# A change to a kernel

A Trainium2 kernel in raw Bass. Each change is traced through the code before it is run; then its result is given, and at the end why.

## The inputs

From the reference program:

~~~python
D_MODEL = 1024
BATCH = 1
SEQ = 256
DEPTH = 2
N_BRANCH = 4
BRANCH_WIDTH = 256
Q_BLOCK = 128
EPS = 1e-6
NEG_BIG = -1e30
DSA_HEADS = 4
DSA_HEAD_DIM = 64
DSA_Q_LATENT = 128
DSA_KV_LATENT = 128
IDX_HEADS = 8
IDX_DIM = 32
TOPK_MAX = 256
RWKV_HEADS = 4
RWKV_HEAD_DIM = 64
RWKV_LORA_W = 64
RWKV_LORA_A = 64
RWKV_LORA_G = 128
RWKV_GN_EPS = 64e-5
MLSTM_HEADS = 4
MLSTM_QK_DIM = 32
MLSTM_V_DIM = 64
MLSTM_CHUNK = 64
CONV_WIDTH = 4
GATE_SOFTCAP = 15.0
FOX_HEADS = 4
FOX_HEAD_DIM = 64
D_FF_DENSE = 2816
N_EXPERTS = 8
TOP_K_EXPERTS = 2
D_FF_EXPERT = 3584
N_DENSE_LAYERS = (DEPTH + 1) // 2
N_MOE_LAYERS = DEPTH // 2
DSA_SPLITS = (DSA_Q_LATENT, DSA_KV_LATENT, IDX_DIM, IDX_HEADS)
RWKV_WIDTH = RWKV_HEADS * RWKV_HEAD_DIM
RWKV_SPLITS = (RWKV_WIDTH, RWKV_WIDTH, RWKV_WIDTH, RWKV_LORA_W, RWKV_LORA_A, RWKV_LORA_G)
FOX_SPLITS = (FOX_HEADS * FOX_HEAD_DIM,) * 3 + (FOX_HEADS,)
GATE_SPLITS = (D_MODEL,) * N_BRANCH
D_IN = sum(GROUP_SPLITS)
~~~

The reference program's inputs, by name, type and shape:

~~~text
x: float32 [1, 256, 1024]
norm_mix_g: float32 [2, 1024]
w_in: float32 [2, 1024, 6964]
dsa_g_cq: float32 [2, 128]
dsa_g_ckv: float32 [2, 128]
dsa_g_kidx: float32 [2, 32]
dsa_w_uq: float32 [2, 128, 4, 128]
dsa_w_qidx: float32 [2, 128, 8, 32]
dsa_w_uv: float32 [2, 4, 128, 64]
rwkv_mu: float32 [2, 1024]
rwkv_w0: float32 [2, 256]
rwkv_w_up: float32 [2, 64, 256]
rwkv_a0: float32 [2, 256]
rwkv_a_up: float32 [2, 64, 256]
rwkv_g_up: float32 [2, 128, 256]
rwkv_k_k: float32 [2, 256]
rwkv_k_a: float32 [2, 256]
rwkv_r_k: float32 [2, 4, 64]
rwkv_ln_g: float32 [2, 256]
rwkv_ln_b: float32 [2, 256]
mlstm_conv_w: float32 [2, 4, 256]
mlstm_conv_b: float32 [2, 256]
mlstm_b_i: float32 [2, 4]
mlstm_b_f: float32 [2, 4]
mlstm_norm_g: float32 [2, 256]
fox_b_f: float32 [2, 4]
w_branch: float32 [2, 4, 256, 1024]
w_out: float32 [2, 1024, 1024]
norm_ffn_g: float32 [2, 1024]
ffn_w1: float32 [1, 1024, 2816]
ffn_w3: float32 [1, 1024, 2816]
ffn_w2: float32 [1, 2816, 1024]
moe_router: float32 [1, 1024, 8]
moe_w1: float32 [1, 8, 1024, 3584]
moe_w3: float32 [1, 8, 1024, 3584]
moe_w2: float32 [1, 8, 3584, 1024]
final_norm_g: float32 [1024]
~~~

## The kernel

This version passes the check below. Parts that the changes do not touch are left out, as marked.

~~~python
import numpy as np
import concourse.bass as bass
import concourse.mybir as mybir
F32 = mybir.dt.float32
F32R = mybir.dt.float32r
ALU = mybir.AluOpType
ACT = mybir.ActivationFunctionType
AX = mybir.AxisListType
P = 128
D = 1024
T = 256
TT = T // P
KC = D // P
# ... lines 14 to 48 left out
    out, before = [], dict(zip(groups[1:], groups))
    after = {g: h for h, g in before.items()}
# ... lines 51 to 111 left out
EXP_GROUPS = FF_EXPERT // 512
# ... lines 113 to 126 left out
HOLD = 96
# ... lines 128 to 130 left out
OVER_PLACE = list(range(EXPERTS)) + [p for p in range(EXPERTS) if PLACE_MOST[p] > PLACE_HOLDS[p] + HOLD]
OVER_FROM = PLACE_HOLDS + [PLACE_HOLDS[p] + HOLD for p in OVER_PLACE[EXPERTS:]]
assert all(PLACE_MOST[p] <= f + HOLD for p, f in list(zip(OVER_PLACE, OVER_FROM))[EXPERTS:])
OVERS = len(OVER_PLACE)
UP, DOWN = "up", "down"
TURNS = []
# ... lines 137 to 155 left out
PAIR_UPS = 2 * EXP_GROUPS
# ... lines 157 to 185 left out
    at, out = 0, {}
# ... lines 187 to 190 left out
CONST, N_CONST = _columns([("ident", 128), ("pair_ones", 128), ("pair_mean", 128), ("negtri", 128), ("masks", 256),
                           ("level", 384), ("ident64", 64), ("reset", 256), ("ones", 256), ("before", 128),
                           ("iota", 256), ("pick", 8), ("key", 8), ("place_rank", 8), ("holds", 8), ("over_from", OVERS), ("eps", 1), ("gn_eps", 1), ("one", 1)])
SMALL, N_SMALL = _columns([("w_uq", 512), ("w_qidx", 256), ("w_uv", 256), ("wa_up", 256), ("g_up", 256), ("router", 64),
# ... lines 195 to 201 left out
        at, n = CONST[name]
# ... lines 203 to 228 left out
def build(nc, x_in, stream, small_in, row_in, const_in, final_in, out):
    sems = {}
    def sem(name):
        if name not in sems:
            sems[name] = nc.alloc_semaphore(name)
        return sems[name]
# ... lines 235 to 237 left out
    xn = sb("xn", [P, TT, D])
# ... lines 239 to 242 left out
    place_i = nc.alloc_sbuf_tensor("place_i", [P, EXPERTS + OVERS], mybir.dt.int32)
# ... lines 244 to 247 left out
    def place(name, shape, dtype):
        n = int(np.prod(shape[1:]))
        t = nc.alloc_sbuf_tensor_at(name, shape, dtype, offset=slab_at + 4 * placed[0])
        placed[0] += -(-n // 8) * 8
        assert placed[0] <= SLAB, (name, placed[0], SLAB)
        return t
    def both(name, shape):
        at = placed[0]
        plain = place(name, shape, F32)
        placed[0] = at
        return plain, place(name + "_r", shape, F32R)
    const, const_r = both("consts", [P, N_CONST])
# ... lines 260 to 262 left out
    high_a = place("high_a", [P, HIGH_MIX, PIECE], F32R)
    placed_hT = placed[0]
    hT_h = place("hT_h", [P, KC, T], F32R)
    hT_l = place("hT_l", [P, KC, T], F32R)
    arena_at = placed[0]
    ARENA = SLAB - arena_at
    arena, arena_r = both("arena", [P, ARENA])
    placed[0] = placed_hT
    hT = place("hT", [P, KC, T], F32)
    placed[0] = arena_at
    high_dense = place("high_dense", [P, HIGH_DENSE - HIGH_MIX, PIECE], F32R)
    denseT_h = place("denseT_h", [P, DENSE_BLOCKS, T], F32R)
    denseT_l = place("denseT_l", [P, DENSE_BLOCKS, T], F32R)
    dsil = place("dsil", [P, 4, T], F32)
    placed[0] = placed_high
    placed[0] += HIGH_MIX * PIECE
    hsel = place("hsel", [P, KC, HOLD], F32)
    hsel_n = place("hsel_n", [P, KC, P // 2], F32)
    actT = place("actT", [P, EXP_BLOCKS, HOLD], F32)
    assert placed[0] <= arena_at
    placed[0] = arena_at
    pairs_high = place("pairs_high", [P, PAIRS - PAIRS_LOW, 2 * PIECE], F32)
# ... lines 285 to 290 stand in the diff
        return pairs_low[:, i, :] if i < PAIRS_LOW else pairs_high[:, i - PAIRS_LOW, :]
    def raw(n):
        if n < FIRST_EXPERT:
            return ring_a[:, ring_slot(n), :]
        at = (n - FIRST_EXPERT) % 2 * PIECE
# ... lines 296 to 303 left out
    pb = [nc.alloc_psum_tensor(f"bank{i}", [P, 512], F32) for i in range(8)]
    ROUNDED = ("negtri", "pick", "ident")
    def c_(name):
        at, n = CONST[name]
        return const_r[:, at:at + n].bitcast(F32) if name in ROUNDED else const[:, at:at + n]
    def exact(name):
        at, n = CONST[name]
        return const_r[:, at:at + n]
    def s_(l, name):
        at, n = SMALL[name]
        return small[:, at:at + n]
    def r_(l, name):
        at, n = ROW[name]
        return row[:, at:at + n]
    top = [0]
    def area(*shape):
        n = int(np.prod(shape))
        a = arena[:, top[0]:top[0] + n]
        top[0] += n
        assert top[0] <= ARENA, top[0]
        if len(shape) == 2:
            a = a.rearrange("p (a b) -> p a b", a=shape[0])
        if len(shape) == 3:
            a = a.rearrange("p (a b c) -> p a b c", a=shape[0], b=shape[1])
        if len(shape) == 4:
            a = a.rearrange("p (a b c d) -> p a b c d", a=shape[0], b=shape[1], c=shape[2])
        return a
# ... lines 331 to 355 left out
    score_r = arena_r[:, top[0]:top[0] + TT * T].rearrange("p (a b) -> p a b", a=TT)
# ... lines 357 to 362 left out
    attn_top = top[0]
    top[0] = shared
# ... lines 365 to 384 left out
    bon = area(2, T)
    Ys, Yc, Yq, gain = Wf, t0, cml, k2
    rwkv_top = top[0]
    top[0] = max(attn_top, rwkv_top)
    mtmp = area(512)
# ... lines 390 to 399 stand in the diff
    rtmp = area(TT, 64)
    over = area(8)
    of_expert = area(8, EXPERTS)
    of_place = area(8, EXPERTS + OVERS + 1)
    sits = area(EXPERTS, EXPERTS)
    placing = yexp[:, 0:512].rearrange("p (q a e) -> p q a e", q=8, a=EXPERTS)
    outranks = yexp[:, 512:512 + EXPERTS * EXPERTS].rearrange("p (a e) -> p a e", a=EXPERTS)
    key, ranked = over[:, 0:8], rtmp[:, 0, 0:8]
    assert top[0] <= ARENA
    assert [SMALL[w][0] for w in ("w_uq", "w_qidx", "w_uv")] == [0, 512, 768] and SMALL["w_uv"][1] == 256
    final_g = small[:, 0:D]
# ... lines 411 to 424 left out
        before = l * len(EP_IN_BANK[b]) + EP_NO[name]
# ... lines 426 to 429 left out
    CHUNKS = (slice(0, 64), slice(64, 128))
    HEADS = [(h, h // 2, slice(64 * (h % 2), 64 * (h % 2) + 64)) for h in range(4)]
    def tsl(tt):
        return slice(tt * P, tt * P + P)
# ... lines 434 to 436 left out
    def _(sp):
        sp.dma_start(x[:, :, :], x_in.rearrange("b (t p) d -> p (b t) d", p=P)).then_inc(sem("x_in"), 16)
        sp.dma_start(const[:, :], const_in).then_inc(sem("const_in"), 16)
        def load(n, before, i=None, step=0):
            src = stream[n] if i is None else stream[bass.ds(i * step + n, 1)].rearrange("a p n -> (a p) n")
            if before is not None:
                sp.wait_ge(sem("piece_used"), before + 1 if i is None else i * step + (before + 1))
# ... lines 444 to 447 left out
        sp.dma_start(row[:, :], row_in[0:1, :].broadcast_to([P, N_ROW])).then_inc(sem("row0_in"), 16)
# ... lines 449 to 456 left out
        def load_pair(p, j, n, before, e=None):
            if before is not None:
                sp.wait_ge(sem("piece_used"), before + 2 if e is None else e * EXP_PIECES + (before + 2))
# ... lines 460 to 495 left out
        for tt in range(TT):
            sp.wait_ge(sem("out_ready"), tt + 1)
            sp.dma_start(out.rearrange("b (t p) d -> p (b t) d", p=P)[:, tt, :], xn[:, tt, :]).then_inc(sem("out_stored"), 16)
        sp.wait_ge(sem("out_stored"), 16 * TT)
    @block.tensor
    def _(pe):
        mm = nc.tensor.matmul
# ... lines 503 to 507 left out
                ins.then_inc(sem("piece_used"), pend[0])
# ... lines 509 to 522 left out
        def hparts(k, cols=slice(0, T)):
            return hT_h[:, k, cols], hT_l[:, k, cols]
        def fm_part(o, n0, kk, at, width, first=True, last=True):
# ... lines 526 to 530 left out
        def tm_part(o, n0, kk, tt, at=0, width=512, first=True, last=True):
# ... lines 532 to 559 left out
                ins.then_inc(sem("piece_used"), 1)
# ... lines 561 to 707 left out
        def ml_qk(l):
            pe.wait_ge(sem("conv_done"), l + 1)
            for h in range(4):
                ep = f"mQ{h}"
                begin(pe, l, ep)
                hs = slice(32 * h, 32 * h + 32)
# ... lines 714 to 982 left out
        def dense():
            drained(pe, 0, "norm_ffn1")
            for g in range(DENSE_GROUPS):
                base = 0 if g % 2 else 4
                blocks = range(4 * g, min(4 * g + 4, DENSE_BLOCKS))
                for w in range(2):
                    n0 = FIRST_DENSE + 4 * g + 2 * w
                    for b in blocks:
                        if w == 0 and b >= 8:
                            pe.wait_ge(sem("dense_mul"), b - 7)
                        for k in range(KC):
# ... lines 994 to 998 left out
                            first, last = parts(pb[base + b % 4][:, w * T:w * T + T], wparts(n0 + k // 4, k % 4, 512, slice(c, c + P)),
                                                (hT_h[:, k, :], hT_l[:, k, :]), k == 0, k == KC - 1)
                            if b == blocks[-1] and k == 4:
                                first.then_inc(sem("piece_used"), 1)
# ... lines 1003 to 1005 left out
            for c in range(DENSE_BLOCKS // 2):
# ... lines 1007 to 1011 left out
                for tt in range(TT):
                    for k in range(2):
                        b = 2 * c + k
                        for half in range(2):
                            _, last = parts(pb[4 + 2 * tt + half][:, :], (denseT_h[:, b, tsl(tt)], denseT_l[:, b, tsl(tt)]),
                                            wparts(n, k, D, slice(half * 512, half * 512 + 512)), b == 0, b == DENSE_BLOCKS - 1)
# ... lines 1018 to 1026 left out
        def route():
            drained(pe, 1, "norm_ffn1")
            drained(pe, 1, "norm_ffn3")
            for tt in range(TT):
                for k in range(KC):
                    ins = mm(pb[4][:, tt * 8:tt * 8 + 8], hT[:, k, tsl(tt)], s_(1, "router")[:, k * 8:k * 8 + 8], start=k == 0, stop=k == KC - 1)
# ... lines 1033 to 1041 left out
        def gather(tag, wide, bank0, chosen):
            width = HOLD if wide else P // 2
            here = 4 if wide else KC
            for k in range(KC):
                at = k % here * width
                for tt in range(TT):
                    ins = mm(pb[bank0 + k // here][:, at:at + width], xn[:, tt, k * P:k * P + P], chosen[:, tt, :],
                             start=tt == 0, stop=tt == 1)
                if k % here == here - 1:
                    ins.then_inc(sem(tag + "gathered"), 1)
        def turn_weights(tag, bank_, at, chosen):
            width = chosen.shape[2]
            for tt in range(TT):
# ... lines 1055 to 1064 stand in the diff
                    for q in range(4):
                        ins = smm(pb[bank0 + r // 2][32 * q:32 * q + 32, 256 * (r % 2):256 * (r % 2) + 256],
                                  lhsT[:, 32 * r:32 * r + 32], rhs[:, 256 * q:256 * q + 256], first and r % 2 == 0, last and r != 0)
            else:
                for half in range(2):
                    ins = smm(pb[bank0][64 * half:64 * half + 64, :], lhsT, rhs[:, 512 * half:512 * half + 512], first, last)
            return ins
        def up(tag, n0, wide, bank0, e=None):
            chosen = hsel if wide else hsel_n
            for c in range(KC):
# ... lines 1075 to 1077 left out
                ins = side_by_side(bank0, chosen[:, c, :], raw(n).rearrange("p (k n) -> p k n", k=2)[:, c % 2, :],
                                   wide, c == 0, c == KC - 1)
                if c == KC - 1:
# ... lines 1081 to 1083 left out
                    ins.then_inc(sem("piece_used"), 1)
# ... lines 1085 to 1099 left out
                    ins.then_inc(sem("piece_used"), 1)
# ... lines 1101 to 1104 left out
                ins.then_inc(sem("piece_used"), 1)
        def scatter_pair(p, tt):
            for half in range(2):
                if tt == 1:
                    pe.wait_ge(sem("main_added"), p * 4 + half + 1)
# ... lines 1110 to 1125 stand in the diff
            last_up = max(t for t, turn_ in enumerate(TURNS[p]) if turn_[0] == UP)
            for t, (kind, wide, g) in enumerate(TURNS[p]):
                n0, u = FIRST_EXPERT + TURN_AT[p][t], TURN_UP[p][t]
# ... lines 1129 to 1134 stand in the diff
                    if u >= 2:
                        pe.wait_ge(sem("main_act"), u - 1)
                    up("main_", n0, wide, 2 * (u % 2))
                else:
                    if g == 0 and wide and p:
                        pe.wait_ge(sem("main_added"), 4 * p)
                    if g == 0 and not wide and p:
                        pe.wait_ge(sem("main_yexp_n"), p)
                    done = 1 + [(k, w, j) for _, (k, w, j) in enumerate(TURNS[p]) if k == UP].index((UP, wide, g)) + p * PAIR_UPS
                    pe.wait_ge(sem("main_actT"), done)
                    down("main_", n0, wide, g)
                if t and TURNS[p][t - 1][0] == UP:
# ... lines 1147 to 1150 left out
                    turn("main_", TURNS[p][t - 1][1], before % 2)
# ... lines 1152 to 1155 left out
                if t == last_up + 1 and p + 1 < len(TURNS):
                    gather_pair(p + 1)
        def over_gather():
            gather("over_", True, 2, pick)
            turn_weights("over_", 7, 0, pickg)
# ... lines 1161 to 1163 left out
                    pe.wait_ge(sem("over_added"), s * 4 + (half + 1))
                scatter_wide(half, tt, True).then_inc(sem("over_scattered"), 1)
        def over_turn(k, g):
            pe.wait_ge(sem("over_act"), k * EXP_GROUPS + (g + 1))
            if g >= 1:
# ... lines 1169 to 1176 stand in the diff
                if g >= 2:
                    pe.wait_ge(sem("over_act"), e * EXP_GROUPS + (g - 1))
                up("over_", PIECES + 4 * g, True, 2 * (g % 2), e)
                if g:
                    over_turn(e, g - 1)
                if g < TT:
                    if g == 0:
                        over_yexp(e)
                    over_scatter(e, g)
            pe.wait_ge(sem("over_pick"), e + 2)
            pe.wait_ge(sem("over_pickT"), e + 1)
# ... lines 1188 to 1190 left out
            for g in range(EXP_GROUPS):
                pe.wait_ge(sem("over_actT"), e * EXP_GROUPS + (g + 1))
                down("over_", PIECES + 4 * EXP_GROUPS + 2 * g, True, g, e)
# ... lines 1194 to 1197 left out
        for p in range(len(TURNS)):
            experts_pair(p)
        yexp_ready(len(TURNS) - 1)
        for tt in range(TT):
            scatter_pair(len(TURNS) - 1, tt)
        pe.wait_ge(sem("over_known"), 1)
        more = pe.value_load(over_i[0:1, 0:1], min_val=0, max_val=1)
        with pe.If(more > 0):
# ... lines 1206 to 1208 left out
            for half in range(2):
                ins = mm(pb[4 + half][:, :], yexp[:, 0:P], yexp[:, 0:512], start=True, stop=True)
            ins.then_inc(sem("over_down"), 1)
            pend[0] = 1
            with pe.Fori(0, OVERS) as e:
                over_expert(e)
            pend[0] = 0
            over_yexp(OVERS)
# ... lines 1217 to 1219 left out
    def _(act_e):
        a = nc.scalar.activation
        done = [0]
        def link(ins):
            done[0] += 1
            ins.then_inc(sem("act_chain"), 1)
            act_e.wait_ge(sem("act_chain"), done[0])
        def split_hi(n, used=None):
            act_e.wait_ge(piece_in(n), 16 * RING_USES[n])
            if used is not None:
                act_e.wait_ge(sem("piece_used"), used + 1)
            a(high(n), raw(n), ACT.Copy).then_inc(sem("split_hi"), 1)
        def norm_stats(l, j):
            for tt in range(TT):
# ... lines 1234 to 1240 left out
                a(stat[:, 2 + tt:3 + tt], stat[:, tt:tt + 1], ACT.Sqrt, bias=c_("eps"), scale=1.0 / D).then_inc(sem("norm_std"), 1)
# ... lines 1242 to 1266 left out
        def evac_probsT(l, eps):
            for i, ep in enumerate(eps):
                full(act_e, l, ep)
                a(probsT[:, 4 * i:4 * i + 4, :].rearrange("p a b -> p (a b)"), bank(ep)[:, :], ACT.Copy).then_inc(freed(ep), 1)
        def step_act(l, s):
# ... lines 1272 to 1286 left out
            elif s == "z_ml":
                full(act_e, l, s + "a")
                a(conv_in[:, :, 3:], bank2(s + "a"), ACT.Copy).then_inc(freed(s + "a"), 1)
            elif s == "z_lat":
                full(act_e, l, s + "a")
                a(z_lat[:, 0, :], bank(s + "a")[:, :], ACT.Copy).then_inc(freed(s + "a"), 1)
            elif s == "z_mvo":
                full(act_e, l, s + "a")
                a(z_mvo[:, 0, :], bank(s + "a")[:, :], ACT.Copy).then_inc(freed(s + "a"), 1)
            elif s == "z_fox":
                full(act_e, l, s + "a")
                a(foxq, bank2(s + "a"), ACT.Copy, scale=64 ** -0.5).then_inc(freed(s + "a"), 1)
            elif s == "z_rw0":
                full(act_e, l, s + "a")
                a(Zr[:, 0:2, 1:], bank2(s + "a"), ACT.Copy).then_inc(freed(s + "a"), 1)
            elif s == "z_rw1":
                full(act_e, l, s + "a")
                a(Zr[:, 4:6, 1:], bank2(s + "a"), ACT.Copy).then_inc(freed(s + "a"), 1)
# ... lines 1305 to 1316 left out
            elif s == "ds_tr":
                full(act_e, l, "dT")
                a(latT, bank2("dT"), ACT.Copy).then_inc(freed("dT"), 1)
            elif s == "ds_q":
                for i in range(2):
                    full(act_e, l, f"dQ{i}")
                    a(dsq[:, 2 * i:2 * i + 2, :], bank2(f"dQ{i}"), ACT.Copy, scale=P ** -0.5).then_inc(freed(f"dQ{i}"), 1)
# ... lines 1324 to 1337 left out
            elif s == "ds_O":
                for i in range(2):
                    full(act_e, l, f"dO{i}")
                    a(dsO[:, 2 * i:2 * i + 2, :], bank2(f"dO{i}"), ACT.Copy).then_inc(freed(f"dO{i}"), 1)
# ... lines 1342 to 1344 left out
            elif s == "ml_gate":
# ... lines 1346 to 1349 left out
                a(g_tmp[0:96, :], g_exp[0:96, :], ACT.Ln, bias=const[0:96, CONST["one"][0]:CONST["one"][0] + 1]).then_inc(sem("gates_ln"), 1)
# ... lines 1351 to 1378 left out
            elif s == "rw_lora":
# ... lines 1380 to 1390 left out
                a(gout, bank2("rG"), ACT.Copy).then_inc(freed("rG"), 1)
# ... lines 1392 to 1396 left out
            elif s == "rw_tr":
                for ep, dst in (("rtV", Vtm), ("rtA", Atm), ("rtB", Btm), ("rtK", Ktm)):
                    full(act_e, l, ep)
                    a(dst.rearrange("p a b -> p (a b)"), bank(ep)[:, :], ACT.Copy).then_inc(freed(ep), 1)
            elif s == "rw_x0":
                for i in range(2):
                    full(act_e, l, f"rX0_{i}")
                    a(Xd[:, 4 * i:4 * i + 4, :].rearrange("p a b -> p (a b)"), bank(f"rX0_{i}")[:, 0:256], ACT.Copy).then_inc(freed(f"rX0_{i}"), 1)
            elif s[:4] == "rw_m" and s[4:].isdigit():
                j = int(s[4])
                for i in range(2):
                    full(act_e, l, f"rZ{j}_{i}")
                    a(Zd[:, 4 * i:4 * i + 4, :].rearrange("p a b -> p (a b)"), bank(f"rZ{j}_{i}")[:, 0:256], ACT.Copy).then_inc(freed(f"rZ{j}_{i}"), 1)
            elif s == "rw_app":
                full(act_e, l, "rLkV")
                a(ALV[:, :, 64:128], bank("rLkV")[:, :].rearrange("p (q v) -> p q v", q=8), ACT.Copy).then_inc(freed("rLkV"), 1)
                for i in range(2):
                    full(act_e, l, f"rXA{i}")
                    a(XALV[:, 4 * i:4 * i + 4, :].rearrange("p a b -> p (a b)"), bank(f"rXA{i}")[:, :], ACT.Copy).then_inc(freed(f"rXA{i}"), 1)
            elif s == "rw_Y":
                full(act_e, l, "rY")
                a(Ys.rearrange("p a b -> p (a b)"), bank("rY")[:, :], ACT.Copy).then_inc(freed("rY"), 1)
# ... lines 1419 to 1426 left out
        for l in range(LAYERS):
# ... lines 1428 to 1437 left out
            if l == 0:
# ... lines 1439 to 1444 left out
                def dense_high(g):
                    for b in range(4 * g, min(4 * g + 4, DENSE_BLOCKS)):
                        act_e.wait_ge(sem("dense_mul"), b + 1)
                        a(denseT_h[:, b, :], dsil[:, b % 4, :], ACT.Copy).then_inc(sem("dense_high"), 1)
# ... lines 1449 to 1458 left out
        def sides(at, wide, w):
            cols = pb[at][:, :].rearrange("p (a w n) -> p a w n", a=2, w=2)[:, :, w, :]
            return [(slice(0, 256), cols)] + ([(slice(256, 384), pb[at + 1][:, w * P:w * P + P].unsqueeze(1))] if wide else [])
        def silu(tag, wide, i):
            for to, cols in sides(2 * i, wide, 0):
                ins = a(sil[:, i, to].rearrange("p (a n) -> p a n", n=P), cols, ACT.Silu)
            ins.then_inc(sem(tag + "silu"), 1)
        def turned(tag, wide, g):
            if wide:
                a(actT[:, 4 * g:4 * g + 4, :].rearrange("p b (r n) -> p r b n", r=THIRDS),
                  pb[6][:, 0:P * THIRDS].rearrange("p (r b n) -> p r b n", r=THIRDS, b=4), ACT.Copy).then_inc(sem(tag + "actT"), 1)
            else:
                a(actT_n[:, 4 * g:4 * g + 4, :], pb[6][:, 0:256].rearrange("p (b n) -> p b n", b=4), ACT.Copy).then_inc(sem(tag + "actT"), 1)
        def yexp_more(tag, s):
            act_e.wait_ge(sem(tag + "down"), s + 1)
            for r in range(THIRDS):
                for q in range(2, 4):
                    ins = a(yexp[32 * r:32 * r + 32, 256 * q:256 * q + 256],
                            pb[4 + r // 2][32 * q:32 * q + 32, 256 * (r % 2):256 * (r % 2) + 256], ACT.Copy)
# ... lines 1478 to 1489 stand in the diff
                    act_e.wait_ge(sem("main_up"), u + 1)
                    if u >= 2:
                        act_e.wait_ge(sem("main_act"), u - 1)
                    silu("main_", wide, u % 2)
                if t and pair[t - 1][0] == UP:
                    act_e.wait_ge(sem("main_turned"), TURN_UP[p][t - 1] + 1)
                    turned("main_", pair[t - 1][1], pair[t - 1][2])
# ... lines 1497 to 1509 stand in the diff
                        if g >= 2:
                            act_e.wait_ge(sem("over_act"), e * EXP_GROUPS + (g - 1))
                        silu("over_", True, g % 2)
                    if g >= 1:
                        act_e.wait_ge(sem("over_turned"), e * EXP_GROUPS + g)
                        turned("over_", True, g - 1)
# ... lines 1516 to 1523 stand in the diff
            a(stat[:, 2 + tt:3 + tt], stat[:, tt:tt + 1], ACT.Sqrt, bias=c_("eps"), scale=1.0 / D).then_inc(sem("norm_std"), 1)
    @block.vector
    def _(ve):
        v = nc.vector
        done = [0]
        def link(ins):
            done[0] += 1
            ins.then_inc(sem("vec_chain"), 1)
            ve.wait_ge(sem("vec_chain"), done[0])
        def tt_(o, i0, i1, op):
            return v.tensor_tensor(o, i0, i1, op)
# ... lines 1535 to 1538 left out
        def split_lo(n):
            ve.wait_ge(sem("split_hi"), SPLIT_NO[n])
            tt_(low(n), raw(n), high(n).bitcast(F32), ALU.subtract).then_inc(sem("split_lo"), 1)
        def norm_rows(j):
            for tt in range(TT):
                ve.wait_ge(sem("norm_std"), 2 * j + tt + 1)
                link(v.reciprocal(stat[:, 4 + tt:5 + tt], stat[:, 2 + tt:3 + tt]))
                ts(xn[:, tt, :], x[:, tt, :], stat[:, 4 + tt:5 + tt], ALU.mult).then_inc(sem("normed"), 1)
        def evac_hT_low(l, step, gains, before):
            for b in range(4):
                for kk in range(2):
# ... lines 1550 to 1553 left out
                    if gains is None:
                        ins = tt_(hT_l[:, k, :], pb[b][:, kk * T:kk * T + T], hi, ALU.subtract)
                    else:
                        ins = stt(hT_l[:, k, :], pb[b][:, kk * T:kk * T + T], gains[:, k:k + 1], hi, ALU.mult, ALU.subtract)
# ... lines 1558 to 1568 left out
        def row_max(l, eps, max_sem, nmax):
            for i, ep in enumerate(eps):
                tt = i // 2
                full(ve, l, ep)
                first = 2 * (i % 2) if ep[0] == "d" else i % 2
# ... lines 1574 to 1585 left out
        def step_vec(l, s):
# ... lines 1587 to 1665 left out
            elif s == "ml_gate":
# ... lines 1667 to 1680 left out
                tt_(g_keys[96:128, :], g_key[fx, :], g_keys[fx, :].bitcast(F32), ALU.subtract).then_inc(sem("gate_sums"), 1)
# ... lines 1682 to 1729 left out
            elif s == "ml_D":
# ... lines 1731 to 1738 left out
                tt_(stat[:, 88:96], stat[:, 80:88], bank("mPos")[:, 0:8], ALU.subtract).then_inc(freed("mPos"), 1)
# ... lines 1740 to 1754 left out
            elif s == "ml_N":
                full(ve, l, "mN")
                tt_(cell.rearrange("p t (h d) -> p (t h) d", h=4), bank2("mN", 64),
                    stat[:, 100:108].unsqueeze(2).broadcast_to([P, 8, 64]), ALU.mult).then_inc(freed("mN"), 1)
# ... lines 1759 to 1793 left out
            elif s == "rw_fm":
# ... lines 1795 to 1799 left out
                tt_(cml, cum, lw, ALU.subtract).then_inc(sem("rw_cum"), 1)
# ... lines 1801 to 1817 left out
            elif s == "rw_prod":
# ... lines 1819 to 1830 left out
                tt_(XT, XT, c_("ident64").unsqueeze(1).broadcast_to([P, 8, 64]), ALU.add).then_inc(sem("rw_xt0"), 1)
# ... lines 1832 to 1845 left out
            elif s == "rw_state":
                full(ve, l, "rRp")
                tt_(RpT, bank2("rRp"), AR[:, :, 1, :], ALU.add).then_inc(freed("rRp"), 1)
                for c in range(2):
                    full(ve, l, f"rP{c}")
                    tt_(PT[:, c, :, :, :].rearrange("p a b c -> p (a b) c"), bank(f"rP{c}")[:, 0:256].rearrange("p (a b) -> p a b", b=64),
                        c_("ident64").unsqueeze(1).broadcast_to([P, 4, 64]), ALU.add).then_inc(freed(f"rP{c}"), 1)
# ... lines 1853 to 1873 left out
            elif s == "rw_gn":
                full(ve, l, "rMean")
                drained(ve, l, "rY")
                tt_(Yc, Ys, bank2("rMean"), ALU.subtract).then_inc(freed("rMean"), 1)
# ... lines 1878 to 1884 left out
            elif s[:2] == "br" or s[:4] == "sum:":
                bi = int(s[-1 if s[:2] == "br" else -3])
                for half in [0] if s[:4] == "sum:" else range(f"sum:br{bi}:0" in SCHEDULE, 2):
                    for tt, ep in ((0, f"br{bi}{half}a"), (1, f"br{bi}{half}b")):
                        cols = slice(half * 512, half * 512 + 512)
# ... lines 1890 to 1892 left out
                        if bi == 0:
                            tt_(xn[:, tt, cols], bank(ep)[:, :], g, ALU.mult).then_inc(freed(ep), 1)
# ... lines 1895 to 1903 left out
            elif s[:3] == "out":
                half = int(s[3])
                for tt, ep in ((0, s + "a"), (1, s + "b")):
                    cols = slice(half * 512, half * 512 + 512)
                    full(ve, l, ep)
                    tt_(x[:, tt, cols], x[:, tt, cols], bank(ep)[:, :], ALU.add).then_inc(freed(ep), 1)
# ... lines 1910 to 1916 left out
        for l in range(LAYERS):
# ... lines 1918 to 1924 left out
            if l == 0:
# ... lines 1926 to 1930 left out
                def dense_low(g):
                    for b in range(4 * g, min(4 * g + 4, DENSE_BLOCKS)):
                        ve.wait_ge(sem("dense_high"), b + 1)
                        tt_(denseT_l[:, b, :], dsil[:, b % 4, :], denseT_h[:, b, :].bitcast(F32), ALU.subtract).then_inc(sem("dense_act"), 1)
# ... lines 1935 to 1942 left out
                for tt in range(TT):
                    ve.wait_ge(sem("dense_down"), tt + 1)
                    for half in range(2):
                        cols = slice(half * 512, half * 512 + 512)
# ... lines 1947 to 1956 left out
        for tt in range(TT):
# ... lines 1958 to 1968 left out
        for tt in range(TT):
# ... lines 1970 to 1977 left out
        for tt in range(TT):
            ins = tt_(rtmp[:, tt, 0:8], took[:, tt, 0:8], rtmp[:, tt, 56:64], ALU.subtract)
        link(ins)
        for tt in range(TT):
            ins = ts(weight[:, tt, 0:8], rtmp[:, tt, 0:8], rtmp[:, tt, 37:38], ALU.mult)
        link(ins)
        for tt in range(TT):
# ... lines 1985 to 1988 left out
        def places():
# ... lines 1990 to 1996 left out
            link(tt_(outranks, key.unsqueeze(1).broadcast_to([P, EXPERTS, EXPERTS]),
                     key.unsqueeze(2).broadcast_to([P, EXPERTS, EXPERTS]), ALU.is_gt))
            link(v.reduce_sum(ranked, outranks, AX.X))
            link(tt_(sits, ranked.unsqueeze(1).broadcast_to([P, EXPERTS, EXPERTS]),
                     c_("place_rank").unsqueeze(2).broadcast_to([P, EXPERTS, EXPERTS]), ALU.is_equal))
            link(tt_(placing, of_expert.unsqueeze(2).broadcast_to([P, 8, EXPERTS, EXPERTS]),
                     sits.unsqueeze(1).broadcast_to([P, 8, EXPERTS, EXPERTS]), ALU.mult))
            link(v.reduce_sum(of_place[:, :, 0:EXPERTS], placing, AX.X))
            v.tensor_copy(place_i[:, 0:EXPERTS], of_place[:, 6, 0:EXPERTS]).then_inc(sem("placed"), 1)
            link(tt_(key, of_place[:, 7, 0:EXPERTS], c_("holds"), ALU.subtract))
# ... lines 2007 to 2009 left out
        g_ffn = s_(1, "g_ffn")
        def overs():
            link(v.tensor_copy(of_place[:, :, EXPERTS:2 * EXPERTS], of_place[:, :, 0:EXPERTS]))
            for i in range(EXPERTS, OVERS):
                at = EXPERTS + i
                ins = v.tensor_copy(of_place[:, :, at:at + 1], of_place[:, :, OVER_PLACE[i]:OVER_PLACE[i] + 1])
            if OVERS > EXPERTS:
                link(ins)
            v.tensor_copy(place_i[:, EXPERTS:EXPERTS + OVERS], of_place[:, 6, EXPERTS:EXPERTS + OVERS]).then_inc(sem("over_placed"), 1)
            link(tt_(of_place[:, 0:2, EXPERTS:EXPERTS + OVERS], of_place[:, 0:2, EXPERTS:EXPERTS + OVERS],
                     c_("over_from").unsqueeze(1).broadcast_to([P, TT, OVERS]), ALU.subtract))
        def choose(wide, at):
            iota = c_("iota")[:, 0:HOLD if wide else 64]
            for tt in range(TT):
                ranks, tooks, weights = (of_place[:, q + tt, at] for q in (0, 2, 4))
                ts((pick if wide else pick_n)[:, tt, :], iota, ranks, ALU.is_equal, tooks, ALU.mult)
                if wide:
                    ins = ts(pickg[:, tt, :], iota, ranks, ALU.is_equal, weights, ALU.mult)
                else:
                    ins = ts(pickg_n[:, tt, :].rearrange("p (a b) -> p a b", a=2), iota.unsqueeze(1).broadcast_to([P, 2, 64]),
                             ranks, ALU.is_equal, weights, ALU.mult)
            return ins
        def hsel_wide(tag, bank0):
            for b in range(2):
                ins = tt_(hsel[:, 4 * b:4 * b + 4, :], pb[bank0 + b][:, 0:4 * HOLD].rearrange("p (a b) -> p a b", a=4),
# ... lines 2035 to 2045 stand in the diff
                for q in range(2):
                    ins = v.tensor_copy(yexp[32 * r:32 * r + 32, 256 * q:256 * q + 256],
                                        pb[4 + r // 2][32 * q:32 * q + 32, 256 * (r % 2):256 * (r % 2) + 256])
            ins.then_inc(sem(tag + "yexp"), 1)
        def yexp_pair(p):
# ... lines 2051 to 2056 stand in the diff
                ve.wait_ge(sem(tag + "scattered"), s * 4 + (2 * tt + half + 1))
                tt_(x[:, tt, cols], x[:, tt, cols], pb[4 + half][:, :], ALU.add).then_inc(sem(tag + "added"), 1)
        def sides(at, wide, w):
            cols = pb[at][:, :].rearrange("p (a w n) -> p a w n", a=2, w=2)[:, :, w, :]
            return [(slice(0, 256), cols)] + ([(slice(256, 384), pb[at + 1][:, w * P:w * P + P].unsqueeze(1))] if wide else [])
        def gate_up(tag, wide, i):
            for to, cols in sides(2 * i, wide, 1):
                ins = tt_(act[:, i, to].rearrange("p (a n) -> p a n", n=P), sil[:, i, to].rearrange("p (a n) -> p a n", n=P), cols, ALU.mult)
            ins.then_inc(sem(tag + "act"), 1)
        def choose_pair(p):
            choose(True, slice(2 * p, 2 * p + 1))
            choose(False, slice(2 * p + 1, 2 * p + 2)).then_inc(sem("main_pick"), 1)
        def choose_over(at):
            choose(True, bass.ds(at, 1)).then_inc(sem("over_pick"), 1)
        places()
# ... lines 2072 to 2077 stand in the diff
            for t, (kind, wide, g) in enumerate(pair):
                if kind == UP:
                    ve.wait_ge(sem("main_silu"), TURN_UP[p][t] + 1)
# ... lines 2081 to 2086 stand in the diff
            if p + 1 < len(TURNS):
                hsel_pair(p + 1)
        yexp_pair(len(TURNS) - 1)
        for tt in range(TT):
            add("main_", len(TURNS) - 1, tt)
        more = ve.value_load(over_i[0:1, 0:1], min_val=0, max_val=1)
        with ve.If(more > 0):
            ve.wait_ge(sem("main_added"), 2 * EXPERTS)
            v.memset(yexp[:, :], 0.0).then_inc(sem("over_ready"), 1)
            choose_over(EXPERTS)
            with ve.Fori(0, OVERS) as e:
# ... lines 2098 to 2111 stand in the diff
        for tt in range(TT):
            v.tensor_copy(stat[:, 136 + tt:137 + tt], c_("one")).then_inc(sem("x_fed"), 1)
        ve.wait_ge(sem("final_in"), 16)
        for tt in range(TT):
            ve.wait_ge(sem("norm_std"), TT * 2 * LAYERS + tt + 1)
            link(v.reciprocal(stat[:, 4 + tt:5 + tt], stat[:, 2 + tt:3 + tt]))
            stt(xn[:, tt, :], x[:, tt, :], stat[:, 4 + tt:5 + tt], final_g, ALU.mult, ALU.mult).then_inc(sem("out_ready"), 1)
    @block.gpsimd
    def _(gp):
        lt = LQ.rearrange("p h t n -> p (h t) n")[:, :, 0:P]
        lvl = c_("level").rearrange("p (a b) -> p a b", a=6)
        for l in range(LAYERS):
            if l == 0:
                gp.wait_ge(sem("const_in"), 16)
            else:
                drained(gp, l - 1, "norm_ffn3")
                gp.dma_start(small[:, :], small_in[l]).then_inc(sem(f"small{l}_in"), 16)
                gp.dma_start(row[:, :], row_in[l:l + 1, :].broadcast_to([P, N_ROW])).then_inc(sem(f"row{l}_in"), 16)
            gp.wait_ge(sem("rw_xt0"), l + 1)
            for j in range(1, 6):
                if j >= 3:
                    full(gp, l, f"rZ{j - 2}_1")
                for cs in CHUNKS:
                    ins = nc.gpsimd.tensor_tensor(levd[j % 2][cs, :, :], lt[cs, :, cs], lvl[cs, j:j + 1, :].broadcast_to([64, 8, 64]), ALU.mult)
                ins.then_inc(sem("rw_level"), 1)
        drained(gp, 1, "out1b")
        gp.dma_start(final_g, final_in.broadcast_to([P, D])).then_inc(sem("final_in"), 16)
    ctx_block.__exit__(None, None, None)
def lay_out(inputs):
# ... lines 2141 to 2146 left out
    def rows(n, w):
        m = w.shape[0] // 256
        pieces[n:n + m].reshape(m, P, 2, D)[...] = w.reshape(m, 2, P, D).transpose(0, 2, 1, 3)
# ... lines 2150 to 2179 left out
    def put(l, name, value, rows_=slice(None)):
        at, width = SMALL[name]
# ... lines 2182 to 2196 left out
        for at, src in ((0, "mlstm_b_i"), (32, "mlstm_b_f"), (64, "fox_b_f")):
# ... lines 2198 to 2212 left out
~~~

## The check

Each version is built for the chip and then run in the instruction-level simulator with its race detector on. The run must end, and the outputs must be finite and agree with the reference within bounds. A version can fail by a data race, a semaphore race, a deadlock, NaN or inf, wrong values, a read of memory that it has not written, or a refusal by the build. The simulator fills memory that was never written with NaN and refuses most reads of bytes that still belong to an earlier tile.

## Change 1, to the kernel above

~~~diff
--- before.py
+++ after.py
@@ -285,6 +285,10 @@
     experts_at = placed[0] - arena_at
     placed[0] = placed_ring
     pairs_low = place("pairs_low", [P, PAIRS_LOW, 2 * PIECE], F32)
+    yexp_h = place("yexp_h", [P, D], F32R)
+    yexp_n_h = place("yexp_n_h", [P, 512], F32R)
+    pickT_l = place("pickT_l", [P, T], F32R)
+    pickT_n_l = place("pickT_n_l", [P, T], F32R)
     assert placed[0] <= placed_hT
     def pair(n):
         i = pair_slot(n)
@@ -390,10 +394,13 @@
     top[0] = experts_at
     sil, act = (area(2, 128 * THIRDS) for _ in range(2))
     actT_n = area(EXP_BLOCKS, P // 2)
-    pick, pickg, pick_n, pickg_n = area(TT, HOLD), area(TT, HOLD), area(TT, P // 2), area(TT, P)
+    picks, pickg, pickg_n = area(TT, HOLD + P // 2), area(TT, HOLD), area(TT, P)
+    pick, pick_n = picks[:, :, 0:HOLD], picks[:, :, HOLD:]
+    yexp_l = arena_r[:, top[0]:top[0] + D]
     yexp = area(D)
     assert CONST["pair_ones"][0] == 128 and CONST["level"] == (768, 384)
-    yexp_n, pickT, pickT_n = const[:, 128:640], const[:, 640:896], const[:, 896:1152]
+    yexp_n, yexp_n_l = const[:, 128:640], const_r[:, 128:640]
+    pickT_h, pickT_n_h = const_r[:, 640:896], const_r[:, 896:1152]
     rank = area(TT, EXPERTS + 1)
     took = area(TT, EXPERTS + 1)
     weight = area(TT, EXPERTS + 1)
@@ -1055,10 +1062,16 @@
                 ins = nc.tensor.transpose(pb[bank_][0:width, at + tt * P:at + tt * P + P], chosen[:, tt, :], ident)
             ins.then_inc(sem(tag + "turned_weights"), 1)
         def scatter_wide(half, tt, alone):
-            return mm(pb[4 + half][:, :], pickT[0:HOLD, tsl(tt)], yexp[0:HOLD, half * 512:half * 512 + 512], start=True, stop=alone)
+            o, cols = pb[4 + half][:, :], slice(half * 512, half * 512 + 512)
+            mm(o, pickT_h[0:HOLD, tsl(tt)], yexp_h[0:HOLD, cols], start=True, stop=False)
+            mm(o, pickT_h[0:HOLD, tsl(tt)], yexp_l[0:HOLD, cols], start=False, stop=False)
+            return mm(o, pickT_l[0:HOLD, tsl(tt)], yexp_h[0:HOLD, cols], start=False, stop=alone)
         def scatter_narrow(half, tt):
             hs = slice(64 * half, 64 * half + 64)
-            return mm(pb[4 + half][:, :], pickT_n[hs, tsl(tt)], yexp_n[hs, :], start=False, stop=True)
+            o = pb[4 + half][:, :]
+            mm(o, pickT_n_h[hs, tsl(tt)], yexp_n_h[hs, :], start=False, stop=False)
+            mm(o, pickT_n_h[hs, tsl(tt)], yexp_n_l[hs, :], start=False, stop=False)
+            return mm(o, pickT_n_l[hs, tsl(tt)], yexp_n_h[hs, :], start=False, stop=True)
         def side_by_side(bank0, lhsT, rhs, wide, first, last):
             if wide:
                 for r in range(THIRDS):
@@ -1110,16 +1123,18 @@
                 scatter_wide(half, tt, False)
                 scatter_narrow(half, tt).then_inc(sem("main_scattered"), 1)
         def yexp_ready(p):
-            pe.wait_ge(sem("main_yexp"), p + 1)
-            pe.wait_ge(sem("main_yexp_more"), p + 1)
-            pe.wait_ge(sem("main_yexp_n"), p + 1)
+            pe.wait_ge(sem("main_yexp_lo"), p + 1)
         def gather_pair(p):
             pe.wait_ge(sem("main_pick"), p + 1)
             if p:
                 pe.wait_ge(sem("main_act"), p * PAIR_UPS)
                 pe.wait_ge(sem("main_pickT"), p)
-            gather("main_", True, 0, pick)
-            gather("main_", False, 2, pick_n)
+            for k in range(KC):
+                at = k % 3 * (HOLD + P // 2)
+                for tt in range(TT):
+                    ins = mm(pb[k // 3][:, at:at + HOLD + P // 2], xn[:, tt, k * P:k * P + P], picks[:, tt, :], start=tt == 0, stop=tt == 1)
+                if k % 3 == 2 or k == KC - 1:
+                    ins.then_inc(sem("main_gathered"), 1)
             turn_weights("main_", 3, 0, pickg)
             turn_weights("main_", 3, T, pickg_n)
         def experts_pair(p):
@@ -1129,6 +1144,8 @@
                 if kind == UP:
                     if g == 0:
                         pe.wait_ge(sem("main_hsel" if wide else "main_hsel_n"), p + 1)
+                    if u % PAIR_UPS == 0:
+                        pe.wait_ge(sem("main_hsel_n"), p + 1)
                     if u == 1:
                         pe.wait_ge(sem("main_hsel_n"), 1)
                         pe.wait_ge(sem("main_pickT"), 1)
@@ -1169,8 +1186,7 @@
                 pe.wait_ge(sem("over_actT"), k * EXP_GROUPS + g)
             turn("over_", True, g % 2)
         def over_yexp(s):
-            pe.wait_ge(sem("over_yexp"), s + 1)
-            pe.wait_ge(sem("over_yexp_more"), s + 1)
+            pe.wait_ge(sem("over_yexp_lo"), s + 1)
         def over_expert(e):
             pe.wait_ge(sem("over_hsel"), e + 1)
             for g in range(EXP_GROUPS):
@@ -1478,12 +1494,21 @@
             ins.then_inc(sem(tag + "yexp_more"), 1)
         def weights_in(p):
             act_e.wait_ge(sem("main_turned_weights"), 2 * p + 2)
-            a(pickT[0:HOLD, :], pb[3][0:HOLD, 0:T], ACT.Copy)
-            a(pickT_n, pb[3][:, T:2 * T], ACT.Copy).then_inc(sem("main_pickT"), 1)
+            a(pickT_h[0:HOLD, :], pb[3][0:HOLD, 0:T], ACT.Copy)
+            a(pickT_n_h, pb[3][:, T:2 * T], ACT.Copy).then_inc(sem("main_pickT_hi"), 1)
+        def yexp_high(tag, s):
+            yexp_more(tag, s)
+            act_e.wait_ge(sem(tag + "yexp_more"), s + 1)
+            act_e.wait_ge(sem(tag + "yexp"), s + 1)
+            ins = a(yexp_h[0:HOLD, :], yexp[0:HOLD, :], ACT.Copy)
+            if tag == "main_":
+                act_e.wait_ge(sem("main_yexp_n"), s + 1)
+                ins = a(yexp_n_h[:, :], yexp_n, ACT.Copy)
+            ins.then_inc(sem(tag + "yexp_hi"), 1)
         weights_in(0)
         for p, pair in enumerate(TURNS):
             if p:
-                yexp_more("main_", p - 1)
+                yexp_high("main_", p - 1)
             for t, (kind, wide, g) in enumerate(pair):
                 u = TURN_UP[p][t]
                 if kind == UP:
@@ -1497,13 +1522,13 @@
                 if p and t == TT:
                     act_e.wait_ge(sem("main_scattered"), 4 * p)
                     weights_in(p)
-        yexp_more("main_", len(TURNS) - 1)
+        yexp_high("main_", len(TURNS) - 1)
         act_e.wait_ge(sem("over_known"), 1)
         more = act_e.value_load(over_i[0:1, 0:1], min_val=0, max_val=1)
         with act_e.If(more > 0):
             act_e.wait_ge(sem("over_ready"), 1)
             with act_e.Fori(0, OVERS) as e:
-                yexp_more("over_", e)
+                yexp_high("over_", e)
                 for g in range(EXP_GROUPS + 1):
                     if g < EXP_GROUPS:
                         act_e.wait_ge(sem("over_up"), e * EXP_GROUPS + (g + 1))
@@ -1516,8 +1541,8 @@
                     if g == 2:
                         act_e.wait_ge(sem("over_scattered"), e * 4 + 4)
                         act_e.wait_ge(sem("over_turned_weights"), e + 1)
-                        a(pickT[0:HOLD, :], pb[7][0:HOLD, 0:T], ACT.Copy).then_inc(sem("over_pickT"), 1)
-            yexp_more("over_", OVERS)
+                        a(pickT_h[0:HOLD, :], pb[7][0:HOLD, 0:T], ACT.Copy).then_inc(sem("over_pickT_hi"), 1)
+            yexp_high("over_", OVERS)
         for tt in range(TT):
             act_e.wait_ge(sem("x_fed"), TT + tt + 1)
             link(a(hT_flat[tt], x[:, tt, :], ACT.Square, accum_out=stat[:, tt:tt + 1]))
@@ -2035,11 +2060,25 @@
                           g_ffn[:, 4 * b:4 * b + 4].unsqueeze(2).broadcast_to([P, 4, HOLD]), ALU.mult)
             ins.then_inc(sem(tag + "hsel"), 1)
         def hsel_pair(p):
-            ve.wait_ge(sem("main_gathered"), 3 * p + 2)
-            hsel_wide("main_", 0)
-            ve.wait_ge(sem("main_gathered"), 3 * p + 3)
-            tt_(hsel_n[:, :, :], pb[2][:, :].rearrange("p (a b) -> p a b", a=KC), g_ffn.unsqueeze(2).broadcast_to([P, KC, 64]), ALU.mult)\
-                .then_inc(sem("main_hsel_n"), 1)
+            width = HOLD + P // 2
+            for dst, first, n, done in ((hsel, 0, HOLD, "main_hsel"), (hsel_n, HOLD, P // 2, "main_hsel_n")):
+                for b in range(3):
+                    ks = slice(3 * b, min(3 * b + 3, KC))
+                    m = ks.stop - ks.start
+                    ve.wait_ge(sem("main_gathered"), 3 * p + b + 1)
+                    ins = tt_(dst[:, ks, :], pb[b][:, 0:m * width].rearrange("p (a b) -> p a b", a=m)[:, :, first:first + n],
+                              g_ffn[:, ks].unsqueeze(2).broadcast_to([P, m, n]), ALU.mult)
+                ins.then_inc(sem(done), 1)
+        def yexp_low(tag, s):
+            ve.wait_ge(sem(tag + "yexp_hi"), s + 1)
+            ins = tt_(yexp_l[0:HOLD, :], yexp[0:HOLD, :], yexp_h[0:HOLD, :].bitcast(F32), ALU.subtract)
+            if tag == "main_":
+                ins = tt_(yexp_n_l, yexp_n, yexp_n_h[:, :].bitcast(F32), ALU.subtract)
+            ins.then_inc(sem(tag + "yexp_lo"), 1)
+        def pickT_low(p):
+            ve.wait_ge(sem("main_pickT_hi"), p + 1)
+            tt_(pickT_l[0:HOLD, :], pb[3][0:HOLD, 0:T], pickT_h[0:HOLD, :].bitcast(F32), ALU.subtract)
+            tt_(pickT_n_l[:, :], pb[3][:, T:2 * T], pickT_n_h.bitcast(F32), ALU.subtract).then_inc(sem("main_pickT"), 1)
         def yexp_in(tag, s):
             ve.wait_ge(sem(tag + "down"), s + 1)
             for r in range(THIRDS):
@@ -2051,6 +2090,7 @@
             yexp_in("main_", p)
             ve.wait_ge(sem("main_down_n"), p + 1)
             v.tensor_copy(yexp_n, pb[7][:, :]).then_inc(sem("main_yexp_n"), 1)
+            yexp_low("main_", p)
         def add(tag, s, tt):
             for half in range(2):
                 cols = slice(half * 512, half * 512 + 512)
@@ -2072,6 +2112,7 @@
         choose_pair(0)
         overs()
         hsel_pair(0)
+        pickT_low(0)
         for p, pair in enumerate(TURNS):
             if p:
                 yexp_pair(p - 1)
@@ -2081,6 +2122,8 @@
                     gate_up("main_", wide, TURN_UP[p][t] % 2)
                 if p and t < TT:
                     add("main_", p - 1, t)
+                if p and t == TT:
+                    pickT_low(p)
                 if t == 8 and p + 1 < len(TURNS):
                     ve.wait_ge(sem("main_turned_weights"), 2 * p + 2)
                     choose_pair(p + 1)
@@ -2098,14 +2141,19 @@
                 ve.wait_ge(sem("over_gathered"), e * 2 + 2)
                 hsel_wide("over_", 2)
                 yexp_in("over_", e)
+                yexp_low("over_", e)
                 for g in range(EXP_GROUPS):
                     ve.wait_ge(sem("over_silu"), e * EXP_GROUPS + (g + 1))
                     gate_up("over_", True, g % 2)
                     if g < TT:
                         add("over_", e, g)
+                    if g == TT:
+                        ve.wait_ge(sem("over_pickT_hi"), e + 1)
+                        tt_(pickT_l[0:HOLD, :], pb[7][0:HOLD, 0:T], pickT_h[0:HOLD, :].bitcast(F32), ALU.subtract).then_inc(sem("over_pickT"), 1)
                     if g == 3:
                         choose_over(ve.snap(e + (EXPERTS + 1)))
             yexp_in("over_", OVERS)
+            yexp_low("over_", OVERS)
             for tt in range(TT):
                 add("over_", OVERS, tt)
         ve.wait_ge(sem("main_added"), 2 * EXPERTS)
~~~

### Trace

1. Hunks in order.
- Placement: `yexp_h` (1024 words), `yexp_n_h` (512), `pickT_l` (256) and `pickT_n_l` (256) go after `pairs_low`.
- Arena: `pick` and `pick_n` become views of `picks` [2, 160]; `yexp_l`, `yexp_n_l`, `pickT_h`, `pickT_n_h` are F32R views.
- Scatters: three F32R matmuls each. `yexp_ready`/`over_yexp` wait only on `*_yexp_lo`.
- `gather_pair`: 160-column outputs in banks 0, 1, 2.
- Up: an added `main_hsel_n` wait at `u % PAIR_UPS == 0`.
- ACT: `weights_in` posts `main_pickT_hi`; `yexp_high` added, also in the over loop.
- Vector: new `hsel_pair`, `yexp_low`, `pickT_low`, over `pickT_l`.

2. Space. The additions are 1024+512+256+256 = 2048 words (8 KiB) under `assert placed[0] <= placed_hT`. `raw(n)` splits into two rows of 1024, so PIECE is 2048: the additions equal one piece. Pairs take two pieces each, so an odd count of pieces leaves exactly that much. PAIRS_LOW and the ring size are left out, so the total cannot be formed. In the arena, 320+192+256 = 768 words replace 192+192+128+256 = 768: no growth.

3. Do the new buffers sit on live bytes? They lie between `pairs_low` and `placed_hT`, the old `ring_a`/`high_a` range. `hsel` starts past `HIGH_MIX * PIECE`, outside it. The first write is `pickT_low(0)`, after routing and `main_turned_weights`; the mixing pieces were consumed by PE before that norm. Expert pieces go to pair slots. No live reader is visible.

4. `yexp_l` is taken before `yexp = area(D)` without moving `top`, so both are the same bytes. Is that a clobber? `yexp_low` writes `yexp - yexp_h` element on element in place, after `*_yexp_hi` shows ACT has read `yexp`. PE's scatters read only `yexp_l` and `yexp_h`, after `*_yexp_lo`. The same holds for `yexp_n_l` on const 128:640. Deliberate and sound.

5. Same-engine reads. ACT reads `yexp` partly written by itself: it waits `yexp_more >= s+1`. Vector reads what its `yexp_in` wrote: `yexp_hi` follows ACT's wait on `yexp >= s+1` and `main_yexp_n >= s+1`, hence those writes have completed. The removed PE waits on yexp, more and n are all implied by `yexp_lo`.

6. Gather counts. k = 2, 5, 7 post, giving 3 per pair, as formerly 2+1. Bank columns: 3*160 = 480, last bank 320, all below 512. `hsel_pair` at b=2 has ks 6:8, m=2, reading 320 columns split to 160: shapes match. The waits 3p+1, 3p+2, 3p+3 agree. The groups in one bank are finished one after another, so a later start clears bits of completed sums only.

7. Banks 0 and 1 are now also read for `hsel_n`. Can up u=0 or 14 overwrite them? `if u % PAIR_UPS == 0` waits `main_hsel_n >= p+1`, posted after the last read of bank 2. The next up, into bank 2, follows that wait on PE. Gathering p+1 into banks 0-2 waits `main_act >= (p+1)*14`. Closed.

8. Bank 3 is read by ACT and then by Vector: `main_pickT_hi` separates them. The next gather waits `main_pickT >= p+1`, now posted by Vector after both reads. Ups to bank 3 in pair p: an up v waits `main_act >= v-1`. If that relied on ACT's third turn, the matching `gate_up` from turn 3 on also stands after Vector's `pickT_low` at t==2. If odd ups are narrow, `side_by_side` never touches bank 3. The turn order is left out, so an order that leaned only on `main_actT` cannot be excluded, though nothing printed shows one.

9. Overwrites of high parts. `yexp_h` for p is written after ACT passed `main_scattered >= 4*p` in turn 2 of pair p, which covers the scatters of p-1. `pickT_h` for p follows the same wait, and `pickT_l` follows `pickT_hi`. The last pair's scatter reads `pickT_l`: its `yexp_lo` is a later Vector increment than `pickT_low(3)`, and the Trainium skill's PSUM page calls the Vector queue strict FIFO; `main_act` waits in later ups give the same order.

10. Deadlock, pair p start. ACT waits Vector's `main_yexp` and `main_yexp_n`; Vector reaches those needing only `main_down` and `main_down_n`, from PE in pair p-1. Vector then waits `yexp_hi`, and ACT needs nothing further from Vector. PE waits `yexp_lo` for its scatters. At t==2 ACT waits `main_scattered >= 4p`; Vector has done `add` for turns 0 and 1, so halves 3 and 4 can go. `hsel_pair(p+1)` at the end of Vector's pair needs the gather, which needs `main_pickT >= p+1`, posted at t==2. No cycle.

11. Over loop, e=0. The memset zeros `yexp`, the dummy matmuls give zero banks 4 and 5, then in, more, hi, lo reach 1 and PE scatters with `over_yexp_lo >= 1`. At g=2 ACT waits scattered >= 4, satisfied by g=0 and 1, plus `over_turned_weights >= 1`, then posts `over_pickT_hi`. Vector's wait at g==2 stands after `gate_up` 2; PE up 4 needs act 3, already posted; up 5 needs `gate_up` 3, after the wait, which ACT can meet since PE's up 2 and turn 1 come earlier. Bank 7 is rewritten after `over_pickT >= e+1`. The last trip and `OVERS` tail repeat this: `over_scattered >= 4e+4` protects `yexp_h`.

12. Legality and values. Every F32R matmul pairs F32R with F32R, each operand written by ACT or Vector under an F32R view. Subtractions have one PSUM input at most, all 4-byte. Rows read are 0:96 and two 64-row halves, all written. Products hh+hl+lh drop only low*low, which is tiny. In each bank the first matmul starts and later ones do not; wide main has stop False and narrow closes, and over closes by `alone`.

13. Forecast: a pass. The riskiest access is Vector's new read of bank 3 in `pickT_low`, closed for the next gather by `pe.wait_ge(sem("main_pickT"), p)`. The remaining doubts are the unseen PAIRS_LOW space and the unseen turn order.

Verdict before the run: it passes the check (chance of passing: 79 in 100).

### Result

The version passed the check.

## Why change 1 passed

A near version failed with a data race:

~~~text
PsumBankConflict: PSUM bank conflict (core 0): PE WRITE(bank0) and the earlier DVE READ(bank0) both use PSUM bank 0, partitions 0-31, and nothing orders them: the earlier instruction is DVE instruction #778 and engine PE is only synchronized with DVE instructions through #777.
Prior Instruction I-16699 : DVE TensorTensor wait:S[main_gathered]>=1 out=[dt.float32@hsel_n_64_set:[[512, 128], [1, 192]]] in=[dt.float32@bank0_set+96:[[512, 128], [160, 3], [1, 64]], dt.float32@smalls_set+1608:[[1649, 128], [1, 3], [0, 64]]] op=AluOpType.mult 
[cut]
~~~

From that version to this one:

~~~diff
--- before.py
+++ after.py
@@ -1145,4 +1145,6 @@
                     if g == 0:
                         pe.wait_ge(sem("main_hsel" if wide else "main_hsel_n"), p + 1)
+                    if u % PAIR_UPS == 0:
+                        pe.wait_ge(sem("main_hsel_n"), p + 1)
                     if u == 1:
                         pe.wait_ge(sem("main_hsel_n"), 1)
~~~

The easiest place to break was bank 0 between `hsel_pair` and the first up turn of a pair. Before the change, `hsel_n` was read from bank 2. Now all three banks hold columns of both widths, and `hsel_pair` passes over them twice: `hsel`, posting `main_hsel`, then `hsel_n`, posting `main_hsel_n`. A wide up with g == 0 waits only for `main_hsel`, yet `up("main_", n0, wide, 2 * (u % 2))` with u = 0 writes banks 0 and 1. Here `if u % PAIR_UPS == 0:` adds `pe.wait_ge(sem("main_hsel_n"), p + 1)`, so PE stays off until the second pass ends.

The near version lacks only those two lines. Its message names DVE #778, which reads `bank0_set+96` with shape [160, 3], [1, 64] into `hsel_n`: the second pass at b = 0. PE is synchronized only through #777, which fits the last `hsel` product, the one that posts `main_hsel`. The PE instruction is not printed; the first wide up of a pair is likely.

The rule comes from the message. The Trainium skill's PSUM page agrees: two engines on one bank and quadrant must be ordered, even at different columns.

On a chip. No chip run of this version is shown, and a pass in the simulator leaves that open.

The trace in hindsight. The forecast was right. Step 7 decided it: it asked whether up 0 or 14 could overwrite banks 0 and 1 while `hsel_n` is still being read, and closed that with the line the near version lacks. Step 13 ranks the bank 3 read in `pickT_low` as riskiest, while the near run failed on bank 0. The conclusions stand, but step 10 has one order backwards: halves 3 and 4 of a scatter wait only for the two `main_added` posts of `add` at turn 0, while `add` at turn 1 itself waits for those halves, so it cannot be what lets them go. Recounted: 2048 added words, 768 = 768 in the arena, 3 posts per pair, 480 columns, 14 ups per pair. Step 2 rested on the unprinted `PAIRS_LOW` and step 8 on the unprinted turn order; the pass settles both for this build and for the simulator's race check.

To carry over. When a change packs two results into the same PSUM banks and a reader drains them in two passes with two semaphores, check that the next writer of each bank waits for the later pass, not only for the result it consumes.
